# A change to a kernel

A Trainium2 kernel in Tile for eight cores. Each change is traced through the code before it is run; then its result is given, and at the end why.

## The inputs

From the reference program:

~~~python
D_MODEL = 1024
BATCH = 1
SEQ = 1024
DEPTH = 1
N_MIXERS = 4
EPS = 1e-6
POOL_WINDOWS = (2, 4, 8, 16)
POOL_GROUP = D_MODEL // len(POOL_WINDOWS)
S5_GROUP = 16
S5_GROUPS = D_MODEL // S5_GROUP
S5_STATE = 64
S5_DT_MIN = 1e-3
S5_DT_MAX = 1e-1
LRU_WIDTH = D_MODEL
LRU_BLOCKS = 4
LRU_BLOCK = LRU_WIDTH // LRU_BLOCKS
LRU_CONV = 4
LRU_C = 8.0
SB_HEADS = 16
SB_HEAD_DIM = D_MODEL // SB_HEADS
SB_Q_BLOCK = 128
FFN_HIDDEN = 2816
FFN_CONV = 3
kernel_name = "interleaved_pool_s5_rglru_stickbreak_trunk"
~~~

The reference program's inputs, by name, type and shape, before any split over the cores:

~~~text
x: bfloat16 [1, 1024, 1024]
norm_mix_g: bfloat16 [1, 1024]
norm_ffn_g: bfloat16 [1, 1024]
pool_w: bfloat16 [1, 4, 256, 256]
pool_b: bfloat16 [1, 1024]
pool_scale: bfloat16 [1, 1024]
s5_lam_re: bfloat16 [0, 64, 64]
s5_lam_im: bfloat16 [0, 64, 64]
s5_log_dt: bfloat16 [0, 64]
s5_b_re: bfloat16 [0, 64, 64, 16]
s5_b_im: bfloat16 [0, 64, 64, 16]
s5_c_re: bfloat16 [0, 64, 16, 64]
s5_c_im: bfloat16 [0, 64, 16, 64]
s5_d: bfloat16 [0, 1024]
s5_w_out: bfloat16 [0, 1024, 2048]
s5_b_out: bfloat16 [0, 2048]
lru_w_in: bfloat16 [0, 1024, 2048]
lru_conv_w: bfloat16 [0, 4, 1024]
lru_conv_b: bfloat16 [0, 1024]
lru_w_a: bfloat16 [0, 4, 256, 256]
lru_b_a: bfloat16 [0, 1024]
lru_w_x: bfloat16 [0, 4, 256, 256]
lru_b_x: bfloat16 [0, 1024]
lru_lam: bfloat16 [0, 1024]
lru_w_out: bfloat16 [0, 1024, 1024]
sb_w_qkv: bfloat16 [0, 1024, 3072]
sb_q_g: bfloat16 [0, 64]
sb_k_g: bfloat16 [0, 64]
sb_w_o: bfloat16 [0, 1024, 1024]
ffn_w_in: bfloat16 [1, 1024, 5632]
ffn_conv_w: bfloat16 [1, 3, 5632]
ffn_conv_b: bfloat16 [1, 5632]
ffn_w_out: bfloat16 [1, 2816, 1024]
~~~

## The kernel

This version passes the check below.

~~~python
import numpy as np
import ml_dtypes
import concourse.bass as bass
from concourse import mybir
from concourse.libnrt import (
    PhysicalAddress,
    get_dma_mask_from_physical,
    logical_to_physical_core_id,
)
BF = mybir.dt.bfloat16
F32 = mybir.dt.float32
ALU = mybir.AluOpType
AF = mybir.ActivationFunctionType
WINDOWS = (2, 4, 8, 16)
EPS = 1e-6
P = 128
D = 1024
T = 256
TH = T + 2
HALO = 17
BW = 143
KT = D // P
NH = 1408
NJ = NH // P
HID = 2816
NODE = 128
NWARM = 24
NPOST = 2
def input_shard_spec():
    return {}
def _band(first):
    b = np.zeros((P, 4, BW), np.float32)
    for gi, w in enumerate(WINDOWS):
        for t in range(BW):
            cnt = min(w, t + 1) if first else w
            for s in range(max(0, t - w + 1), min(t, P - 1) + 1):
                b[s, gi, t] += 1.0 / cnt
            if t < P:
                b[t, gi, t] -= 1.0
    return b
def _halo():
    b = np.zeros((P, 4, HALO), np.float32)
    for gi, w in enumerate(WINDOWS):
        for i in range(HALO):
            s = i - HALO
            for j in range(HALO):
                t = j - 2
                if t - w + 1 <= s <= t:
                    b[i, gi, j] += 1.0 / w
                if s == t:
                    b[i, gi, j] -= 1.0
    return b
CB = 2 * BW
CK = CB
CH = CK + 2 * 15
CI = CH + 2 * HALO
CS = CI + P
CCOLS = CS + 2
def _table():
    inner, first, halo = _band(False), _band(True), _halo()
    tab = np.zeros((2, 2, P, CCOLS), np.float32)
    for v, band in enumerate((first, inner)):
        for h in range(2):
            t, gs = tab[v, h], slice(2 * h, 2 * h + 2)
            t[:, :CB] = band[:, gs].reshape(P, CB)
            t[:, CK:CH] = inner[:, gs, :15].reshape(P, 30)
            if v:
                t[:, CH:CI] = halo[:, gs].reshape(P, 2 * HALO)
                t[HALO - 2, CS] = t[HALO - 1, CS + 1] = 1.0
                t[32, CS : CS + 2] = 1.0
            t[:, CI:CS] = np.eye(P)
    return tab.reshape(4 * P, CCOLS).astype(ml_dtypes.bfloat16)
def kernel(tc, ins, outs):
    nc = tc.nc
    ET = mybir.EngineType
    x = ins["x"][0]
    out = outs[0][0]
    w_in = ins["ffn_w_in"][0]
    w_out = ins["ffn_w_out"][0]
    conv_w = ins["ffn_conv_w"][0]
    conv_b = ins["ffn_conv_b"][0]
    tab_d = nc.inline_tensor(_table(), name="pool_bands")
    with (
        tc.sbuf_pool(name="const", bufs=1) as cp,
        tc.sbuf_pool(name="work", bufs=4) as wp,
        tc.psum_pool(name="ps", bufs=6) as pp,
        tc.psum_pool(name="pso", bufs=2) as po,
    ):
        xt = [[cp.tile([P, 512], BF, name=f"x{t}_{o}") for o in range(2)] for t in range(2)]
        xh = cp.tile([P, 512], BF, name="xh")
        nc.vector.memset(xh[:], 0.0)
        xq = cp.tile([HALO, 2, 512], BF, name="xq")
        sel = cp.tile([P, TH], BF, name="sel")
        tab = cp.tile([P, CCOLS], BF, name="tab")
        pw = cp.tile([P, 4, 256], BF, name="pw")
        rows = cp.tile([33, 2, 512], BF, name="rows")
        vec = cp.tile([8, P], BF, name="vec")
        cw = cp.tile([2 * NJ, 4, P], BF, name="cw")
        chunks = [(0, 2), (2, 4), (4, 6), (6, 8), (8, 11)]
        wit = {
            (s, a, o): cp.tile([P, 4, (b - a) * P], BF, name=f"wi{s}_{a}_{o}") for a, b in chunks for s in range(2) for o in range(2)}
        wi = {}
        for a, b in chunks:
            for s in range(2):
                for j in range(a, b):
                    for k in range(KT):
                        wi[s, j, k] = wit[s, a, k // 4][:, k % 4, (j - a) * P : (j - a + 1) * P]
        wo = [cp.tile([P, NJ, 512], BF, name=f"wo{o}") for o in range(2)]
        pieces = [(0, 0, 256), (0, 256, 512), (1, 0, 256), (1, 256, 384), (1, 384, 512)]
        npc = len(pieces)
        gtile = [cp.tile([P, 8, 256], BF, name=f"gath{i}") for i in range(4)]
        gath = [g[:] for g in gtile[:3]] + [gtile[3][:, :, i * P : (i + 1) * P] for i in range(2)]
        hid = cp.tile([P, NJ, T], BF, name="hid")
        hidp = cp.tile([P, NJ, T], BF, name="hidp")
        dT = [cp.tile([P, 2, TH], BF, name=f"dT{i}") for i in range(2)]
        pwf = [cp.tile([P, 2, 256], BF, name=f"pwf{i}") for i in range(2)]
        x1g = [cp.tile([P, 2, TH], BF, name=f"x1g{i}") for i in range(4)]
        ssm = cp.tile([P, TH], F32, name="ssm")
        ssp = cp.tile([P, TH], F32, name="ssp")
        ones = cp.tile([P, P], BF, name="ones")
        epst = cp.tile([P, 1], F32, name="epst")
        def load_wi(arm, a, b, o, s):
            half = arm.logical % 2
            r0, c0 = (half ^ o) * 512, s * HID + half * NH
            nc.sync.dma_start(
                out=wit[s, a, o][:], in_=w_in[r0 : r0 + 512, c0 + a * P : c0 + b * P].rearrange("(k p) f -> p k f", p=P))
        with tc.manual_schedule(engines={ET.Activation}):
            for arm in tc.SwitchCoreId([ET.Activation], n=NODE):
                h0 = max(arm.logical % 8 // 2 * T - HALO, 0)
                nc.scalar.dma_start(out=xq[:], in_=x[h0 : h0 + HALO, :].rearrange("s (q f) -> s q f", q=2))
            nc.scalar.preload_act_table_set("natural_log_exp_and_others")
        for arm in tc.SwitchCoreId([ET.SP], n=NODE):
            r = arm.logical % 8
            t0, half = r // 2 * T, r % 2
            v0 = (2 * (t0 > 0) + half) * P
            h0 = t0 - HALO if t0 else 0
            q = nc.sync
            cols = [slice((half ^ o) * 512, (half ^ o) * 512 + 512) for o in range(2)]
            with tc.manual_schedule(engines={ET.SP}):
                for t in range(2):
                    for o in range(2):
                        q.dma_start(out=xt[t][o][:], in_=x[t0 + t * P : t0 + (t + 1) * P, cols[o]])
                q.dma_start(out=tab[:], in_=tab_d[v0 : v0 + P, :])
                q.dma_start(out=xh[0:32, :], in_=x[h0 : h0 + 32, cols[0]])
                q.dma_start(out=pw[:], in_=ins["pool_w"][0, 2 * half : 2 * half + 2].rearrange("g (k p) d -> p (g k) d", p=P))
                for o in range(2):
                    for s in range(2):
                        load_wi(arm, 0, 2, o, s)
                for s in range(2):
                    c0 = s * HID + half * NH
                    q.dma_start(
                        out=cw[s * NJ : (s + 1) * NJ, 0:3, :], in_=conv_w[:, c0 : c0 + NH].rearrange("k (t p) -> t k p", p=P))
                    q.dma_start(
                        out=cw[s * NJ : (s + 1) * NJ, 3, :], in_=conv_b[c0 : c0 + NH].rearrange("(t p) -> t p", p=P))
                for s in range(2):
                    load_wi(arm, 2, 4, 0, s)
        with tc.manual_schedule(engines={ET.Pool}):
            for arm in tc.SwitchCoreId([ET.Pool], n=NODE):
                c0 = arm.logical % 2 * 512
                for i, nm in enumerate(("pool_scale", "pool_b")):
                    nc.gpsimd.dma_start(out=rows[32:33, i, :], in_=ins[nm][0:1, c0 : c0 + 512])
                for i, nm in enumerate(("norm_mix_g", "norm_ffn_g")):
                    nc.gpsimd.dma_start(
                        out=vec[4 * i : 4 * i + 4, :], in_=ins[nm][0, c0 : c0 + 512].rearrange("(k p) -> k p", p=P))
        nc.vector.memset(ones[:], 1.0 / D)
        nc.vector.memset(sel[:], 0.0)
        nc.vector.memset(sel[32:33, :], 1.0)
        nc.vector.memset(epst[:], EPS)
        hchunks = [(0, 8), (8, 10), (10, 11)]
        nh = len(hchunks)
        with tc.collective(
            replica_groups=[list(range(8))],
            shared_outs=[hidp[:], x1g[2][:], x1g[3][:], ssp[:]] + [g[:] for g in gtile],
            sems=nh + npc + 1 + 2,
        ) as cc, tc.manual_schedule(engines={ET.PE, ET.Activation, ET.DVE, ET.Pool}):
            ident = tab[:, CI:CS]
            def pair():
                return [pp.tile([P, 512], F32, name="ps")[:, 0:TH] for _ in range(2)]
            def to_partner(items):
                for arm in tc.SwitchCoreId([ET.Pool], n=NODE):
                    ph = arm.pa.phys
                    pa = PhysicalAddress.from_phys(ph ^ 1)
                    for dst, src, sem in items:
                        cc.remote_dma(
                            dst, src, remote_sem=sem, pid=pa.pnc, routing_id=pa.rid,
                            dma_engine_mask=get_dma_mask_from_physical(ph, ph ^ 1))
            wps = pp.tile([P, 512], F32, name="ps")
            def warm(n):
                for i in range(n):
                    nc.tensor.matmul(wps[:, 0:P], ones[:], ones[:], start=True, stop=True)
            warm(NWARM)
            psb = po.tile([P, 512], F32, name="pso")
            nc.tensor.matmul(psb[:], sel[32:33, 0:P], rows[32:33, 0, :], start=True, stop=True)
            warm(11)
            psv = po.tile([P, 512], F32, name="pso")[:, 0:8]
            nc.tensor.matmul(psv, vec[:, :], ident[:8, :8], start=True, stop=True)
            ssd = cp.tile([P, 3], F32, name="ssd")
            ssa = cp.tile([P, 3], F32, name="ssa")
            sst = cp.tile([P, 3], F32, name="sst")
            lnr = cp.tile([P, 3], F32, name="lnr")
            rr = cp.tile([P, 3], F32, name="rr")
            nc.vector.memset(ssd[:], 0.0)
            nc.vector.memset(ssa[:], 0.0)
            b1 = cp.tile([P, 2, BW], BF, name="b1")
            b2 = cp.tile([P, 2, P], BF, name="b2")
            b0 = cp.tile([P, 2, HALO], BF, name="b0")
            nc.vector.memset(b0[:], 0.0)
            band = tab[:, 0:CB].rearrange("p (g t) -> p g t", g=2)
            pscb = cp.tile([P, 512], BF, name="pscb")
            def ssq_a(c, n, xa):
                sqa = wp.tile([P, 512], BF, name="sqa")
                nc.scalar.activation(sqa[:n], xa, AF.Square, accum_out=ssa[:n, c : c + 1])
            def ssq_d(c, n, xd):
                sqd = wp.tile([P, 512], BF, name="sqd")
                nc.vector.scalar_tensor_tensor(
                    out=sqd[:n], in0=xd, scalar=1.0, in1=xd, op0=ALU.mult, op1=ALU.mult, accum_out=ssd[:n, c : c + 1])
            ssq_a(0, P, xt[0][0][:])
            ssq_a(1, HALO, xq[:, 0, :])
            ssq_d(1, HALO, xq[:, 1, :])
            ssq_d(0, P, xt[0][1][:])
            nc.gpsimd.tensor_add(sst[:, 0:2], ssd[:, 0:2], ssa[:, 0:2])
            nc.gpsimd.tensor_mul(xh[32:33, :], rows[32:33, 0, :], rows[32:33, 1, :])
            ssq_a(2, P, xt[1][0][:])
            ssq_d(2, P, xt[1][1][:])
            nc.vector.tensor_copy(pscb[:], psb[:])
            nc.scalar.activation(sst[:, 2:3], ssa[:, 2:3], AF.Identity, bias=epst[:], scale=1.0 / D)
            nc.scalar.activation(lnr[:, 0:2], sst[:, 0:2], AF.Ln, bias=epst[:], scale=1.0 / D)
            nc.scalar.activation(lnr[:, 2:3], ssd[:, 2:3], AF.Ln, bias=sst[:, 2:3], scale=1.0 / D)
            nc.scalar.activation(rr[:, 0:2], lnr[:, 0:2], AF.Exp, scale=-0.5)
            nc.scalar.activation(rr[:, 2:3], lnr[:, 2:3], AF.Exp, scale=-0.5)
            nc.scalar.activation(
                b2[:, :, 0:15], tab[:, CK:CH].rearrange("p (g t) -> p g t", g=2), AF.Copy, scale=rr[:, 2:3])
            vecT = cp.tile([P, 8], F32, name="vecT")
            nc.vector.tensor_scalar(out=b1[:].rearrange("p g t -> p (g t)"), in0=tab[:, 0:CB], scalar1=rr[:, 0:1], scalar2=None, op0=ALU.mult)
            nc.vector.tensor_scalar(
                out=b0[:HALO].rearrange("p g t -> p (g t)"), in0=tab[:HALO, CH:CI], scalar1=rr[:HALO, 1:2], scalar2=None, op0=ALU.mult)
            nc.vector.tensor_scalar(out=b2[:, :, 15:], in0=band[:, :, 15:P], scalar1=rr[:, 2:3], scalar2=None, op0=ALU.mult)
            nc.scalar.copy(vecT[:], psv)
            nc.scalar.copy(sel[:33, 0:2], tab[:33, CS:CCOLS])
            sq = [cp.tile([P, 2, TH], BF, name=f"sq{i}") for i in range(2)]
            h2T = [cp.tile([P, 2, TH], BF, name=f"h2T{i}") for i in range(4)]
            gmix, gffn = vecT[:, 0:4], vecT[:, 4:8]
            def cs(c):
                return slice(c * P, (c + 1) * P)
            def pool_a(gi):
                v = pair()
                for k in range(2):
                    nc.tensor.matmul(v[k][:, 2:145], xt[0][0][:, cs(2 * gi + k)], b1[:, gi, :], start=True, stop=False, skip_group_check=True)
                for k in range(2):
                    nc.tensor.matmul(v[k][:, 0:17], xh[:, cs(2 * gi + k)], b0[:, gi, :], start=False, stop=False, skip_group_check=True)
                return v
            def pool_b(gi, v):
                for k in range(2):
                    nc.tensor.matmul(v[k][:, 130:258], xt[1][0][:, cs(2 * gi + k)], b2[:, gi, :], start=False, stop=True, skip_group_check=True)
            def proj_id(gi, v, o):
                nc.tensor.matmul(v[o][:, 2:130], xt[0][0][:, cs(2 * gi + o)], ident, start=True, stop=False, skip_group_check=True)
                nc.tensor.matmul(v[o][:, 130:258], xt[1][0][:, cs(2 * gi + o)], ident, start=False, stop=False, skip_group_check=True)
            def proj_sel(gi, v, o):
                nc.tensor.matmul(v[o], xh[:, cs(2 * gi + o)], sel[:], start=False, stop=False, skip_group_check=True)
            def proj_b(gi, v):
                for o in range(2):
                    for k in range(2):
                        nc.tensor.matmul(v[o], pwf[gi][:, k, cs(o)], dT[gi][:, k, :], start=False, stop=(k == 1), skip_group_check=True)
                for k in range(2):
                    g = gffn[:, 2 * gi + k : 2 * gi + k + 1]
                    if gi or not k:
                        nc.vector.tensor_mul(x1g[gi][:, k, :], v[k], g.broadcast_to([P, TH]))
                    else:
                        nc.scalar.activation(x1g[gi][:, k, :], v[k], AF.Identity, scale=g)
                for k in range(2):
                    nc.scalar.activation(sq[gi][:, k, :], v[k], AF.Square)
            def fold(gi, eng):
                eng.tensor_mul(
                    pwf[gi][:], pw[:, 2 * gi : 2 * gi + 2, :], pscb[:, gi * 256 : (gi + 1) * 256].unsqueeze(1).broadcast_to([P, 2, 256]))
            p0 = pair()
            p1 = [po.tile([P, 512], F32, name="pso")[:, 0:TH] for _ in range(2)]
            proj_id(0, p0, 0)
            proj_id(0, p0, 1)
            v0 = pool_a(0)
            proj_id(1, p1, 0)
            pool_b(0, v0)
            v1 = pool_a(1)
            pool_b(1, v1)
            proj_id(1, p1, 1)
            proj_sel(0, p0, 0)
            proj_sel(0, p0, 1)
            proj_sel(1, p1, 0)
            def evac_d(gi, k, v, eng):
                g = gmix[:, 2 * gi + k : 2 * gi + k + 1]
                if eng is nc.vector:
                    eng.tensor_mul(dT[gi][:, k, :], v[k], g.broadcast_to([P, TH]))
                else:
                    eng.activation(dT[gi][:, k, :], v[k], AF.Identity, scale=g)
            fold(0, nc.vector)
            fold(1, nc.gpsimd)
            evac_d(0, 0, v0, nc.vector)
            evac_d(0, 1, v0, nc.scalar)
            evac_d(1, 0, v1, nc.vector)
            evac_d(1, 1, v1, nc.scalar)
            proj_b(0, p0)
            proj_sel(1, p1, 1)
            proj_b(1, p1)
            x1T = cp.tile([P, 4, TH], BF, name="x1T")
            for k in range(4):
                nc.vector.tensor_copy(x1T[:, k, :], (p0 + p1)[k])
            nc.vector.tensor_copy(wit[0, 2, 1][0:1, 0, 0:1], x1T[0:1, 3, 0:1])
            def ffn_mm(v, s, j, src, ks=range(KT)):
                for k in ks:
                    nc.tensor.matmul(v[s], wi[s, j, k], src[k // 2][:, k % 2, :], start=(k == 0), stop=(k == KT - 1))
            pss = pp.tile([P, 512], F32, name="ps")
            def stat(gi):
                for k in range(2):
                    nc.tensor.matmul(pss[:, 0:TH], ones[:], sq[gi][:, k, :], start=(gi == 0 and k == 0), stop=(gi == 1 and k == 1))
            vj = [pair() for _ in range(NPOST)]
            for k in range(4):
                if k == 3:
                    stat(0)
                for s in range(2):
                    ffn_mm(vj[0], s, 0, x1g, range(k, k + 1))
            stat(1)
            for j in range(1, NPOST):
                for s in range(2):
                    ffn_mm(vj[j], s, j, x1g, range(4))
            nc.scalar.copy(ssm[:], pss[:, 0:TH])
            for arm in tc.SwitchCoreId([ET.SP], n=NODE):
                half = arm.logical % 2
                with tc.manual_schedule(engines={ET.SP}):
                    for a, b in chunks[1:]:
                        for o in range(a == 2, 2):
                            for s in range(2):
                                load_wi(arm, a, b, o, s)
                    for o in range(2):
                        k0, c0 = (half ^ o) * NH, half * 512
                        nc.sync.dma_start(out=wo[o][:], in_=w_out[k0 : k0 + NH, c0 : c0 + 512].rearrange("(k p) f -> p k f", p=P))
            xs = cc.sems[nh + npc + 1 :]
            to_partner([(x1g[2][:], x1g[0][:], xs[0]), (x1g[3][:], x1g[1][:], xs[0]), (ssp[:], ssm[:], xs[1])])
            cc.wait_inc(xs[0], 32, acquire=[x1g[2][:], x1g[3][:]])
            cc.wait_inc(xs[1], 16, acquire=[ssp[:]])
            psc2 = po.tile([P, 512], F32, name="pso")
            cwT = cp.tile([P, 4, 2 * NJ], F32, name="cwT")
            for k in range(4):
                nc.tensor.matmul(
                    psc2[:, k * 22 : (k + 1) * 22], cw[:, k, :], ident[:22, :22], start=(k == 0), stop=(k == 3), skip_group_check=True)
            tot = cp.tile([P, TH], F32, name="tot")
            nc.vector.tensor_add(tot[:], ssm[:], ssp[:])
            nc.vector.tensor_copy(cwT[:].rearrange("p k j -> p (k j)"), psc2[:, 0:88])
            for k in (4, 6):
                for j in range(NPOST):
                    for s in range(2):
                        ffn_mm(vj[j], s, j, x1g, range(k, k + 2))
            lns = cp.tile([P, TH], F32, name="lns")
            nc.scalar.activation(lns[:], tot[:], AF.Ln, bias=epst[:])
            rstb = cp.tile([P, TH], BF, name="rstb")
            nc.scalar.activation(rstb[:], lns[:], AF.Exp, scale=-0.5)
            nc.scalar.preload_act_table_set("silu_and_others")
            rb2 = rstb[:].unsqueeze(1).broadcast_to([P, 2, TH])
            zt = [wp.tile([P, 2, TH], BF, name="zt") for _ in range(NPOST)]
            def post(j, s):
                nc.vector.tensor_mul(zt[j][:, s, :], vj[j][s], rstb[:])
            for gi in range(2):
                for k in range(2):
                    nc.vector.tensor_mul(h2T[gi][:, k, :], x1g[gi][:, k, :], rstb[:])
            nc.vector.tensor_mul(h2T[2][:], x1g[2][:], rb2)
            post(0, 0)
            nc.vector.tensor_mul(h2T[3][:], x1g[3][:], rb2)
            post(0, 1)
            for j in range(1, NPOST):
                post(j, 0)
                post(j, 1)
            def taps(z, s, j):
                ji = s * NJ + j
                w = [cwT[:, i, ji : ji + 1] for i in range(4)]
                return [z[:, i : i + T] for i in range(3)], w, [wp.tile([P, T], BF, name=f"c{i}{s}") for i in range(3)]
            def stt(o, z, w, add):
                nc.vector.scalar_tensor_tensor(out=o[:], in0=z, scalar=w, in1=add[:], op0=ALU.mult, op1=ALU.add)
            def silu(p):
                sg = wp.tile([P, T], BF, name="sg")
                nc.scalar.activation(sg[:], p[1][:], AF.Silu)
                return sg
            def gate(p, sg):
                nc.vector.tensor_mul(hid[:, p[0], :], sg[:], p[2][:])
            prev = None
            for j in range(NJ):
                if j >= NPOST:
                    v = pair()
                    if j == NPOST:
                        for k in range(0, KT, 2):
                            for s in range(2):
                                ffn_mm(v, s, j, h2T, range(k, k + 2))
                    else:
                        for s in range(2):
                            ffn_mm(v, s, j, h2T)
                    z = v
                else:
                    z = [zt[j][:, 0, :], zt[j][:, 1, :]]
                zv, wv, cv = taps(z[0], 0, j)
                zg, wg, cg = taps(z[1], 1, j)
                nc.scalar.activation(cv[2][:], zv[2], AF.Identity, bias=wv[3], scale=wv[2])
                nc.scalar.activation(cv[1][:], zv[1], AF.Identity, scale=wv[1])
                hv = wp.tile([P, T], BF, name="hv")
                hg = wp.tile([P, T], BF, name="hg")
                last = j == NJ - 1
                if last:
                    sg = silu(prev)
                nc.scalar.activation(cg[2][:], zg[2], AF.Identity, bias=wg[3], scale=wg[2])
                if prev and not last:
                    sg = silu(prev)
                stt(cv[0], zv[0], wv[0], cv[2])
                if last:
                    gate(prev, sg)
                    nc.vector.tensor_add(hv[:], cv[0][:], cv[1][:])
                stt(cg[1], zg[1], wg[1], cg[2])
                if not last:
                    nc.vector.tensor_add(hv[:], cv[0][:], cv[1][:])
                stt(hg, zg[0], wg[0], cg[1])
                if prev and not last:
                    gate(prev, sg)
                prev = (j, hg, hv)
            gate(prev, silu(prev))
            to_partner([(hidp[:, a:b, :], hid[:, a:b, :], cc.sems[i]) for i, (a, b) in enumerate(hchunks)])
            for i, (a, b) in enumerate(hchunks):
                cc.wait_inc(cc.sems[i], 16, acquire=[hidp[:, a:b, :]])
            out_ps = []
            def resid(i):
                t, c0, c1 = pieces[i]
                for k in range(c0 // P, c1 // P):
                    nc.tensor.matmul(
                        out_ps[i][:, k * P - c0 : (k + 1) * P - c0], x1T[:, k, 2 + t * P : 2 + (t + 1) * P], ident,
                        start=(t > 0 and k == c0 // P), stop=False, skip_group_check=True)
            def mul(i, o, k0, k1):
                t, c0, c1 = pieces[i]
                src = hidp if o else hid
                for k in range(k0, k1):
                    nc.tensor.matmul(
                        out_ps[i], src[:, k, t * P : (t + 1) * P], wo[o][:, k, c0:c1],
                        start=(t == 0 and o == 0 and k == 0), stop=(o == 1 and k == NJ - 1), skip_group_check=True)
            for t, c0, c1 in pieces:
                out_ps.append(pp.tile([P, 512], F32, name="ps")[:, 0 : c1 - c0])
            for i in range(2):
                mul(i, 0, 0, 10)
            for i in range(npc):
                resid(i)
            for i in range(2):
                mul(i, 0, 10, 11)
            for i in range(2):
                mul(i, 1, 0, 11)
            for i in range(2, npc):
                mul(i, 0, 0, 11)
                mul(i, 1, 0, 11)
            for i in range(npc):
                nc.scalar.copy(gath[i][:, 0, :], out_ps[i])
            gsem = cc.sems[nh : nh + npc + 1]
            for arm in tc.SwitchCoreId([ET.Pool, ET.SP], n=2 * NODE):
                lg, ph = arm.logical, arm.pa.phys
                r = lg % 8
                def phys(q):
                    return logical_to_physical_core_id(lg - r + q, arm.node_id_4, trn_type="TRN2")
                def store(t, c0, g, r0, r1):
                    for h in range(2):
                        nc.sync.dma_start(
                            out=out.rearrange("(g t p) (h f) -> t h p g f", g=4, t=2, h=2)[t, h][:, r0 // 2 : r1 // 2, c0 : c0 + 256],
                            in_=g.rearrange("p (g h) f -> h p g f", h=2)[h][:, r0 // 2 : r1 // 2, :])
                def wait(sem, g, r0, r1):
                    n = sum(get_dma_mask_from_physical(phys(q), ph).bit_count() for q in range(r0, r1))
                    cc.wait_inc(sem, n, acquire=[g[:, r0:r1, :]])
                if r:
                    pa = PhysicalAddress.from_phys(phys(0))
                    for i in range(npc):
                        late = i == npc - 1 and r > 3
                        cc.remote_dma(
                            gath[i][:, r, :], gath[i][:, 0, :], remote_sem=gsem[i + late], pid=pa.pnc, routing_id=pa.rid,
                            dma_engine_mask=get_dma_mask_from_physical(ph, phys(0)))
                else:
                    for i in range(3):
                        wait(gsem[i], gath[i], 1, 8)
                        store(pieces[i][0], pieces[i][1], gath[i], 0, 8)
                    wait(gsem[3], gath[3], 1, 8)
                    wait(gsem[4], gath[4], 1, 4)
                    store(1, 256, gtile[3][:], 0, 4)
                    wait(gsem[5], gath[4], 4, 8)
                    store(1, 256, gtile[3][:], 4, 8)
~~~

## The check

Each version is built for the chip and then run in the instruction-level simulator with its race detector on. The run must end, and the outputs must be finite and agree with the reference within bounds. A version can fail by a data race, a semaphore race, a deadlock, NaN or inf, wrong values, a read of memory that it has not written, or a refusal by the build. The simulator fills memory that was never written with NaN and refuses most reads of bytes that still belong to an earlier tile. Tile gives a tile its slot at its first write; tiles of one tag take their slots in the order in which the code first writes them, while other ready work may be reordered; a deadlock over slots is found when the kernel is built.

## Change 1, to the kernel above

~~~diff
--- before.py
+++ after.py
@@ -95,7 +95,7 @@
         pw = cp.tile([P, 4, 256], BF, name="pw")
         rows = cp.tile([33, 2, 512], BF, name="rows")
         vec = cp.tile([8, P], BF, name="vec")
-        cw = cp.tile([2 * NJ, 4, P], BF, name="cw")
+        cw = cp.tile([8 * NJ, P], BF, name="cw")
         chunks = [(0, 2), (2, 4), (4, 6), (6, 8), (8, 11)]
         wit = {
             (s, a, o): cp.tile([P, 4, (b - a) * P], BF, name=f"wi{s}_{a}_{o}") for a, b in chunks for s in range(2) for o in range(2)}
@@ -115,8 +115,7 @@
         dT = [cp.tile([P, 2, TH], BF, name=f"dT{i}") for i in range(2)]
         pwf = [cp.tile([P, 2, 256], BF, name=f"pwf{i}") for i in range(2)]
         x1g = [cp.tile([P, 2, TH], BF, name=f"x1g{i}") for i in range(4)]
-        ssm = cp.tile([P, TH], F32, name="ssm")
-        ssp = cp.tile([P, TH], F32, name="ssp")
+        sqs = [cp.tile([P, TH], BF, name=f"sqs{i}") for i in range(2)]
         ones = cp.tile([P, P], BF, name="ones")
         epst = cp.tile([P, 1], F32, name="epst")
         def load_wi(arm, a, b, o, s):
@@ -148,10 +147,10 @@
                         load_wi(arm, 0, 2, o, s)
                 for s in range(2):
                     c0 = s * HID + half * NH
+                    o = 4 * NJ * s
                     q.dma_start(
-                        out=cw[s * NJ : (s + 1) * NJ, 0:3, :], in_=conv_w[:, c0 : c0 + NH].rearrange("k (t p) -> t k p", p=P))
-                    q.dma_start(
-                        out=cw[s * NJ : (s + 1) * NJ, 3, :], in_=conv_b[c0 : c0 + NH].rearrange("(t p) -> t p", p=P))
+                        out=cw[o : o + 3 * NJ, :].rearrange("(k t) p -> k t p", k=3), in_=conv_w[:, c0 : c0 + NH].rearrange("k (t p) -> k t p", p=P))
+                    q.dma_start(out=cw[o + 3 * NJ : o + 4 * NJ, :], in_=conv_b[c0 : c0 + NH].rearrange("(t p) -> t p", p=P))
                 for s in range(2):
                     load_wi(arm, 2, 4, 0, s)
         with tc.manual_schedule(engines={ET.Pool}):
@@ -170,7 +169,7 @@
         nh = len(hchunks)
         with tc.collective(
             replica_groups=[list(range(8))],
-            shared_outs=[hidp[:], x1g[2][:], x1g[3][:], ssp[:]] + [g[:] for g in gtile],
+            shared_outs=[hidp[:], x1g[2][:], x1g[3][:], sqs[1][:]] + [g[:] for g in gtile],
             sems=nh + npc + 1 + 2,
         ) as cc, tc.manual_schedule(engines={ET.PE, ET.Activation, ET.DVE, ET.Pool}):
             ident = tab[:, CI:CS]
@@ -238,6 +237,7 @@
             nc.scalar.copy(vecT[:], psv)
             nc.scalar.copy(sel[:33, 0:2], tab[:33, CS:CCOLS])
             sq = [cp.tile([P, 2, TH], BF, name=f"sq{i}") for i in range(2)]
+            sqp = [cp.tile([P, TH], BF, name=f"sqp{i}") for i in range(2)]
             h2T = [cp.tile([P, 2, TH], BF, name=f"h2T{i}") for i in range(4)]
             gmix, gffn = vecT[:, 0:4], vecT[:, 4:8]
             def cs(c):
@@ -300,28 +300,27 @@
             proj_b(0, p0)
             proj_sel(1, p1, 1)
             proj_b(1, p1)
+            nc.vector.tensor_add(sqp[0][:], sq[0][:, 0, :], sq[0][:, 1, :])
+            nc.vector.tensor_add(sqp[1][:], sqp[0][:], sq[1][:, 0, :])
+            nc.vector.tensor_add(sqs[0][:], sqp[1][:], sq[1][:, 1, :])
             x1T = cp.tile([P, 4, TH], BF, name="x1T")
             for k in range(4):
-                nc.vector.tensor_copy(x1T[:, k, :], (p0 + p1)[k])
-            nc.vector.tensor_copy(wit[0, 2, 1][0:1, 0, 0:1], x1T[0:1, 3, 0:1])
+                nc.scalar.copy(x1T[:, k, :], (p0 + p1)[k])
+            nc.vector.tensor_copy(wit[0, 2, 1][0:1, 0, 0:1], sqs[0][0:1, 0:1])
             def ffn_mm(v, s, j, src, ks=range(KT)):
                 for k in ks:
                     nc.tensor.matmul(v[s], wi[s, j, k], src[k // 2][:, k % 2, :], start=(k == 0), stop=(k == KT - 1))
             pss = pp.tile([P, 512], F32, name="ps")
-            def stat(gi):
-                for k in range(2):
-                    nc.tensor.matmul(pss[:, 0:TH], ones[:], sq[gi][:, k, :], start=(gi == 0 and k == 0), stop=(gi == 1 and k == 1))
+            def stat(i):
+                nc.tensor.matmul(pss[:, 0:TH], ones[:], sqs[i][:], start=(i == 0), stop=(i == 1))
             vj = [pair() for _ in range(NPOST)]
             for k in range(4):
-                if k == 3:
-                    stat(0)
                 for s in range(2):
                     ffn_mm(vj[0], s, 0, x1g, range(k, k + 1))
-            stat(1)
             for j in range(1, NPOST):
                 for s in range(2):
                     ffn_mm(vj[j], s, j, x1g, range(4))
-            nc.scalar.copy(ssm[:], pss[:, 0:TH])
+            stat(0)
             for arm in tc.SwitchCoreId([ET.SP], n=NODE):
                 half = arm.logical % 2
                 with tc.manual_schedule(engines={ET.SP}):
@@ -333,23 +332,21 @@
                         k0, c0 = (half ^ o) * NH, half * 512
                         nc.sync.dma_start(out=wo[o][:], in_=w_out[k0 : k0 + NH, c0 : c0 + 512].rearrange("(k p) f -> p k f", p=P))
             xs = cc.sems[nh + npc + 1 :]
-            to_partner([(x1g[2][:], x1g[0][:], xs[0]), (x1g[3][:], x1g[1][:], xs[0]), (ssp[:], ssm[:], xs[1])])
+            to_partner([(x1g[2][:], x1g[0][:], xs[0]), (x1g[3][:], x1g[1][:], xs[0]), (sqs[1][:], sqs[0][:], xs[1])])
             cc.wait_inc(xs[0], 32, acquire=[x1g[2][:], x1g[3][:]])
-            cc.wait_inc(xs[1], 16, acquire=[ssp[:]])
+            cc.wait_inc(xs[1], 16, acquire=[sqs[1][:]])
             psc2 = po.tile([P, 512], F32, name="pso")
-            cwT = cp.tile([P, 4, 2 * NJ], F32, name="cwT")
-            for k in range(4):
-                nc.tensor.matmul(
-                    psc2[:, k * 22 : (k + 1) * 22], cw[:, k, :], ident[:22, :22], start=(k == 0), stop=(k == 3), skip_group_check=True)
-            tot = cp.tile([P, TH], F32, name="tot")
-            nc.vector.tensor_add(tot[:], ssm[:], ssp[:])
-            nc.vector.tensor_copy(cwT[:].rearrange("p k j -> p (k j)"), psc2[:, 0:88])
+            cwT = cp.tile([P, 2, 4, NJ], F32, name="cwT")
+            nc.tensor.matmul(psc2[:, 0 : 8 * NJ], cw[:], ident[: 8 * NJ, : 8 * NJ], start=True, stop=True)
+            nc.vector.tensor_copy(cwT[:].rearrange("p s k j -> p (s k j)"), psc2[:, 0 : 8 * NJ])
             for k in (4, 6):
                 for j in range(NPOST):
                     for s in range(2):
                         ffn_mm(vj[j], s, j, x1g, range(k, k + 2))
+                    if k == 4 and j == 0:
+                        stat(1)
             lns = cp.tile([P, TH], F32, name="lns")
-            nc.scalar.activation(lns[:], tot[:], AF.Ln, bias=epst[:])
+            nc.scalar.activation(lns[:], pss[:, 0:TH], AF.Ln, bias=epst[:])
             rstb = cp.tile([P, TH], BF, name="rstb")
             nc.scalar.activation(rstb[:], lns[:], AF.Exp, scale=-0.5)
             nc.scalar.preload_act_table_set("silu_and_others")
@@ -368,8 +365,7 @@
                 post(j, 0)
                 post(j, 1)
             def taps(z, s, j):
-                ji = s * NJ + j
-                w = [cwT[:, i, ji : ji + 1] for i in range(4)]
+                w = [cwT[:, s, i, j : j + 1] for i in range(4)]
                 return [z[:, i : i + T] for i in range(3)], w, [wp.tile([P, T], BF, name=f"c{i}{s}") for i in range(3)]
             def stt(o, z, w, add):
                 nc.vector.scalar_tensor_tensor(out=o[:], in0=z, scalar=w, in1=add[:], op0=ALU.mult, op1=ALU.add)
~~~

### Trace

1. Hunks in order.
- `cw` goes from `[22, 4, P]` to `[88, P]`.
- `ssm`/`ssp` (F32) give way to `sqs[0..1]` (BF, `[P, 258]`).
- The SP loads of `conv_w`/`conv_b` write row ranges of `cw`, the first through a `(k t) p -> k t p` view.
- `shared_outs` lists `sqs[1]` in place of `ssp`.
- New `sqp[0..1]`, BF `[P, 258]`.
- Three DVE adds form `sqs[0]`; the `x1T` copies move to ACT; the `wit[0, 2, 1]` anchor reads `sqs[0]`.
- `stat` is one matmul per half; `stat(0)` stands after the local FFN matmuls; the `ssm` copy is gone.
- The exchange sends `sqs[0]` into `sqs[1]` on `xs[1]`.
- One matmul makes `psc2`; `cwT` is `[P, 2, 4, 11]`; `tot` is gone.
- `stat(1)` runs after k=4, j=0; `Ln` reads `pss`.
- `taps` indexes `cwT[:, s, i, j]`.

2. Row coverage of `cw`. For s=0, o=0: rows 0..32 from `conv_w`, 33..43 from `conv_b`. For s=1, o=44: rows 44..76 and 77..87. Together 0..87, with no gap and no overlap by named index. Row 44s + 11k + t holds tap k of block t, with k=3 the bias. The matmul output column carries the same number, and `"p s k j -> p (s k j)"` flattens to 44s + 11k + j. So `cwT[:, s, i, j]` is tap i of block j. The bias at `w[3]` comes from row 44s + 33 + j. The indexing is consistent.

3. How does the DMA walk `cw[o : o + 3 * NJ, :].rearrange("(k t) p -> k t p", k=3)`? Dim 0 has 3 entries, 11 partitions apart; dim 1 has 11 entries, 1 partition apart; dim 2 has 128 elements. A later dim therefore steps whole partitions. The Trainium skill's DMA page says that such an SBUF-side pattern builds and runs but mis-addresses on the chip, since the partition comes from dim 0. The old destination, `cw[s * NJ : (s + 1) * NJ, 0:3, :]`, had partitions in dim 0 only.
If the walk is the chip's, rows 0, 11 and 22 would take 11 × 256 = 2816 bytes each, past their 256-byte row, and rows 1..10 would stay unwritten.
If the walk is flat, partition × row plus element, then k and t merge into one step of one row with count 33, and rows 0..32 land exactly. The named region is a contiguous block of rows, so the two dims are mergeable on the destination. The Trainium skill's SBUF page says that flat indexing of an access pattern reads a whole-row step as a move to another partition, and that the chip does not. Which reading the simulator takes is not in the printed lines. This place stays open as a risk.

4. Operands of the new transpose matmul. `cw[:]` is K=88, M=128, BF; `ident[:88, :88]` is K=88, N=88, BF; both start at partition 0. Output is `psc2[:, 0:88]` F32, 352 bytes, inside one bank. `start=True, stop=True` clears and writes once. One DVE read of PSUM follows. Legal.

5. Statistic arithmetic. `sqp[0]` = sq[0]k0 + sq[0]k1, `sqp[1]` adds sq[1]k0, `sqs[0]` adds sq[1]k1: four tiles of 128 channels, the local 512. `ones` holds 1/1024, so `stat(0)` plus `stat(1)` gives the mean over 1024. `Ln` adds `epst`, and `Exp` with -0.5 gives the inverse root, as before. Do bf16 partial sums spoil it? Each add rounds by at most 2^-9 relative, on positive terms, and the 128-partition sum averages that. The result is then stored in BF `rstb` anyway. Finite and close. These are elementwise adds, not accumulator outputs.

6. Who writes before each read? `sq[0]` and `sq[1]` come from ACT in `proj_b` before the adds. `sqs[0]` is written by DVE before `stat(0)`, the anchor and the remote send. `sqs[1]` has no local writer; it is in `shared_outs`, filled by the partner, and acquired by `cc.wait_inc(xs[1], 16, acquire=[sqs[1][:]])` before `stat(1)`. One transfer feeds `xs[1]` and two feed `xs[0]`, against waits of 16 and 32. The counts match.

7. PSUM slots of tag `ps`, six. First writes: wps, p0 pair, v0 pair, v1 pair (seven, the seventh reusing wps after `warm(11)`), then vj[0] pair, vj[1] pair, now `pss` last. vj[0], vj[1] and pss take five of the six slots that p0, v0 and v1 held. p0 is released by the `x1g`, `sq` and `x1T` reads. The `x1T` copies are now on ACT, which depends there on `proj_b` matmuls already issued. v0 and v1 are released by `evac_d`. The j=2 pair takes the sixth slot and then that of `pss`, freed by `Ln`. Its matmuls need `h2T`, hence `rstb`, in any case. Does `post` wait on that pair? No; the DVE order puts all posts before `taps` for j=2. No cycle.

8. Longer accumulation group in `pss`. `stat(0)` opens with start; `stat(1)` continues without it. Between them PE writes the `vj` banks and `psc2`, none of them the `pss` bank, so the written-bits survive. The `vj[0]` group stays open across this in its own banks. `Ln` on ACT reads `pss` only after `stat(1)`; no other engine touches that bank.

9. Engine order for a hang. PE: `stat(0)` waits on DVE's three adds, which wait on ACT squares, which wait on `proj_b`. Pool's send waits on the same adds, not on any PE wait for the partner. PE then runs `psc2`, which needs `po`'s p1 slot, released by DVE/ACT reads of p1 that precede. Next k=4, j=0 needs `x1g[2]`, then `stat(1)` needs `sqs[1]`. Each core sends before it needs the reply, so the pair cannot block each other.

10. The anchor `wit[0, 2, 1][0:1, 0, 0:1]` still precedes the SP load of that tile in code; the load overwrites it, so its value is harmless. It is ordered as a write-after-write on a tracked tile. Removing `ssm`, `ssp` and `tot` leaves no reader of those names in the diff or the kernel below it.

11. Weighing. Slots, waits, sums and indices close. The riskiest new access is the split-partition destination in step 3. By named rows it covers 0..32 and 44..76 exactly, and the contiguous merge of k and t closes it under flat indexing. A chip-like walk would leave rows unwritten, and the transpose would then meet unwritten data. The printed lines name a merge-able contiguous block with the right order, so the forecast is a pass, with that risk held open.

Verdict before the run: it passes the check (chance of passing: 60 in 100).

### Result

The version read memory that it had not written, or went out of bounds.

~~~text
concourse.bass_interp.WorkerFailure: Worker process crashed during simulation: 1 (exit code 1), 2 (exit code 1), 3 (exit code 1), 4 (exit code 1), 5 (exit code 1), 6 (exit code 1), 7 (exit code 1), 8 (exit code 1)
Worker 1 raised ValueError: cw_118: access pattern [[1408, 3], [1, 1408]] at element offset 0, with 2-byte elements, spans bytes [0, 2816) of each partition, counted from the tensor's first byte there, but the tensor's bytes there are [0, 256). On trn2 a run past the end does not wrap into the next partition: it lands on whatever is allocated after the tensor in the same one. Keep the access inside the tensor, or allocate one tensor that covers the whole range
(The other workers' errors are in this exception's `raised`, and on stderr.)
~~~

## Trying a fix

Step 3 found this. The `[[1408, 3], [1, 1408]]` pattern at offset 0 is s=0's `conv_w` load into `cw`: 11 rows of 128 elements run along one partition, 2816 bytes against 256. One DMA per tap keeps partitions in dim 0, for both values of `s`.

~~~diff
--- before.py
+++ after.py
@@ -149,6 +149,6 @@
                     c0 = s * HID + half * NH
                     o = 4 * NJ * s
-                    q.dma_start(
-                        out=cw[o : o + 3 * NJ, :].rearrange("(k t) p -> k t p", k=3), in_=conv_w[:, c0 : c0 + NH].rearrange("k (t p) -> k t p", p=P))
+                    for k in range(3):
+                        q.dma_start(out=cw[o + k * NJ : o + (k + 1) * NJ, :], in_=conv_w[k, c0 : c0 + NH].rearrange("(t p) -> t p", p=P))
                     q.dma_start(out=cw[o + 3 * NJ : o + 4 * NJ, :], in_=conv_b[c0 : c0 + NH].rearrange("(t p) -> t p", p=P))
                 for s in range(2):
~~~

Each of the six tap loads writes 11 whole rows of 256 bytes, so no pattern leaves its row, and with the two bias loads rows 0..87 are written before the transpose. Rows keep the order 44s + 11k + t that `cwT` expects. SP issues four more DMAs, with no new space. The remaining risk is a fault in the moved statistic or its PSUM slots that the first stop hid; the trace's counts there look sound. Chance of passing: 87 in 100.

The patched version passed the check.

The run confirms the cure in the simulator; the patched version was not run on a chip. The program now writes all 66 tap rows, adds no ordering, and keeps the 88-row `cw` and its single transpose. It gives up only the single `conv_w` load for each `s`, now three. No other printed SBUF-side DMA pattern steps partitions in a later dim.

## Why change 1 failed

The Trainium skill's DMA page decides it: the partition comes from dim 0 alone, and later steps run on inside that row. Before the change, the taps lay in `cw`'s free dim and dim 0 held the 11 blocks.

By that page's trn2 measurement, a chip would be harmed: for s=0, partitions 0, 11 and 22 each take 2560 bytes over whatever follows `cw`, and 30 tap rows stay unwritten.

The trace in hindsight. Step 3 reached the place and the number 2816, then left it open: "Which reading the simulator takes is not in the printed lines." Step 11 closed it with "the contiguous merge of k and t closes it under flat indexing". Flat indexing is the reading that the two cited skill pages reject for the chip, and the DMA page's `(k p) f -> p k f` example is the same kind of view. The check's own failure list includes a read of memory that the version has not written, which is what step 3's chip-like walk would lead to.

The merge was also weighed on one side only. The pair t and p merges as well (step 128, inner length 128), and that merge stays inside a partition. Being a contiguous block of rows in `cw` proves nothing, because rows are partitions. Step 2's coverage, "rows 0..32", holds for names only.

The transpose and semaphore findings in steps 4, 6, 8 and 9, step 7's conclusion that there is no cycle, and the `cwT` indexing in step 2, agree with the code, and the patched version keeps those lines. Step 5's rounding bound is too small by a factor of two: a bf16 value has eight significant bits, so rounding to nearest errs by up to 2^-8 relative, not 2^-9. Its conclusion stands, since the patched version passed with the same adds.

To carry over. When a change splits the partition dim of an SBUF-side DMA pattern by `rearrange`, write out its steps and counts: if any dim after the first steps one or more whole rows, the run stays in one partition, so compare its bytes with the tile's row.
